# A change to a kernel

A Trainium2 kernel in Tile for eight cores. Each change is traced through the code before it is run; then its result is given, and at the end why.

## The reference

~~~python
import jax, jax.numpy as jnp
from jax import lax
import numpy as np
D_MODEL = 1024
BATCH = 1
SEQ = 512
DEPTH = 2
GRID_W = 64
CTX_LEN = 256
N_HEADS = 16
HEAD_DIM = D_MODEL // N_HEADS
NA_ROWS = 8
NA_COLS = 16
CONV_WIDTH = 3
FFN_HIDDEN = -(-8 * D_MODEL // (3 * 256)) * 256
EPS = 1e-6
NEG_INF = -1e30
kernel_name = "hybrid_conv_natten_prefix_dit"
def _rms_norm(x, g):
    xf = x.astype(jnp.float32)
    y = xf * lax.rsqrt(jnp.mean(xf * xf, axis=-1, keepdims=True) + EPS)
    return (y * g.astype(jnp.float32)).astype(x.dtype)
def _modulate(h, shift, scale):
    return h * (1 + scale) + shift
def _swiglu(h, w_in, w_out):
    gate, up = jnp.split(h @ w_in, 2, axis=-1)
    return (jax.nn.silu(gate) * up) @ w_out
def _short_conv_mixer(h, w_in, conv_w, w_out):
    b_gate, c_gate, u = jnp.split(h @ w_in, 3, axis=-1)
    z = c_gate * u
    n = z.shape[1]
    pad = CONV_WIDTH // 2
    zp = jnp.pad(z, ((0, 0), (pad, pad), (0, 0)))
    zc = sum(conv_w[j] * zp[:, j:j + n] for j in range(CONV_WIDTH))
    return (b_gate * zc) @ w_out
def _qkv_heads(h, w_qkv, g_q, g_k):
    q, k, v = jnp.split(h @ w_qkv, 3, axis=-1)
    shp = h.shape[:-1] + (N_HEADS, HEAD_DIM)
    return _rms_norm(q.reshape(shp), g_q), _rms_norm(k.reshape(shp), g_k), v.reshape(shp)
def _neighbourhood_attention(h, hc, w_qkv, g_q, g_k, rpb, w_out, with_ctx_out):
    bsz, n, _ = h.shape
    rows = n // GRID_W
    kh = min(NA_ROWS, rows)
    scale = HEAD_DIM ** -0.5
    q, k, v = _qkv_heads(h, w_qkv, g_q, g_k)
    qc, kc, vc = _qkv_heads(hc, w_qkv, g_q, g_k)
    q_g = q.reshape(bsz, rows, GRID_W, N_HEADS, HEAD_DIM)
    k_g = k.reshape(bsz, rows, GRID_W, N_HEADS, HEAD_DIM)
    v_g = v.reshape(bsz, rows, GRID_W, N_HEADS, HEAD_DIM)
    col = jnp.arange(GRID_W)
    col_start = jnp.clip(col - NA_COLS // 2, 0, GRID_W - NA_COLS)
    col_ok = (col[None, :] >= col_start[:, None]) & (col[None, :] < col_start[:, None] + NA_COLS)
    dc = jnp.clip(col[None, :] - col[:, None] + NA_COLS - 1, 0, 2 * NA_COLS - 2)
    def row_block(r):
        r_start = jnp.clip(r - kh // 2, 0, rows - kh)
        q_r = lax.dynamic_index_in_dim(q_g, r, axis=1, keepdims=False)
        k_r = lax.dynamic_slice_in_dim(k_g, r_start, kh, axis=1)
        v_r = lax.dynamic_slice_in_dim(v_g, r_start, kh, axis=1)
        dr = r_start + jnp.arange(kh) - r + NA_ROWS - 1
        bias = rpb[:, dr][:, :, dc].astype(jnp.float32)
        bias = jnp.where(col_ok[None, None], bias, NEG_INF).transpose(0, 2, 1, 3)
        s_win = jnp.einsum('bqhd,brkhd->bhqrk', q_r, k_r,
                           preferred_element_type=jnp.float32) * scale + bias[None]
        s_ctx = jnp.einsum('bqhd,bchd->bhqc', q_r, kc,
                           preferred_element_type=jnp.float32) * scale
        s = jnp.concatenate([s_win.reshape(bsz, N_HEADS, GRID_W, kh * GRID_W), s_ctx], axis=-1)
        p = jax.nn.softmax(s, axis=-1).astype(v.dtype)
        p_win = p[..., :kh * GRID_W].reshape(bsz, N_HEADS, GRID_W, kh, GRID_W)
        p_ctx = p[..., kh * GRID_W:]
        return (jnp.einsum('bhqrk,brkhd->bqhd', p_win, v_r)
                + jnp.einsum('bhqc,bchd->bqhd', p_ctx, vc))
    o = lax.map(row_block, jnp.arange(rows))
    o = jnp.moveaxis(o, 0, 1).reshape(bsz, n, D_MODEL)
    y = o @ w_out
    if not with_ctx_out:
        return y, None
    sc = jnp.einsum('bqhd,bkhd->bhqk', qc, kc, preferred_element_type=jnp.float32) * scale
    pc = jax.nn.softmax(sc, axis=-1).astype(vc.dtype)
    oc = jnp.einsum('bhqk,bkhd->bqhd', pc, vc).reshape(bsz, hc.shape[1], D_MODEL)
    return y, oc @ w_out
def setup_float32(seed: int = 0) -> dict:
    key = jax.random.key(0)
    ks = jax.random.split(key, 18)
    D = D_MODEL
    n_conv = (DEPTH + 1) // 2
    n_attn = DEPTH // 2
    def nrm(k, shape):
        return jax.random.normal(k, shape, jnp.float32)
    def lin(k, shape, fan_in, gain=1.0):
        return nrm(k, shape) * (gain * fan_in ** -0.5)
    def norm_gain(k, shape):
        return 1.0 + 0.05 * nrm(k, shape)
    return {
        "x": nrm(ks[0], (BATCH, SEQ, D)),
        "c": nrm(ks[1], (BATCH, D)),
        "ctx": nrm(ks[2], (BATCH, CTX_LEN, D)),
        "c_ctx": nrm(ks[3], (D,)),
        "w_ada": lin(ks[4], (DEPTH, D, 6 * D), D, 0.5),
        "b_ada": 0.02 * nrm(ks[5], (DEPTH, 6 * D)),
        "norm_mix": norm_gain(ks[6], (DEPTH, D)),
        "norm_ffn": norm_gain(ks[7], (DEPTH, D)),
        "conv_w_in": lin(ks[8], (n_conv, D, 3 * D), D),
        "conv_w": lin(ks[9], (n_conv, CONV_WIDTH, D), CONV_WIDTH),
        "conv_w_out": lin(ks[10], (n_conv, D, D), D),
        "attn_w_qkv": lin(ks[11], (n_attn, D, 3 * D), D),
        "attn_q_norm": norm_gain(ks[12], (n_attn, HEAD_DIM)),
        "attn_k_norm": norm_gain(ks[13], (n_attn, HEAD_DIM)),
        "attn_rpb": 0.02 * nrm(ks[14], (n_attn, N_HEADS, 2 * NA_ROWS - 1, 2 * NA_COLS - 1)),
        "attn_w_out": lin(ks[15], (n_attn, D, D), D),
        "ffn_w_in": lin(ks[16], (DEPTH, D, 2 * FFN_HIDDEN), D),
        "ffn_w_out": lin(ks[17], (DEPTH, FFN_HIDDEN, D), FFN_HIDDEN),
    }
def reference_float32(x, c, ctx, c_ctx, w_ada, b_ada, norm_mix, norm_ffn,
              conv_w_in, conv_w, conv_w_out,
              attn_w_qkv, attn_q_norm, attn_k_norm, attn_rpb, attn_w_out,
              ffn_w_in, ffn_w_out):
    for i in range(DEPTH):
        update_ctx = i < DEPTH - 1
        j = i // 2
        mod = jax.nn.silu(c) @ w_ada[i] + b_ada[i]
        mod_c = jax.nn.silu(c_ctx) @ w_ada[i] + b_ada[i]
        sh1, sc1, g1, sh2, sc2, g2 = jnp.split(mod[:, None, :], 6, axis=-1)
        sh1c, sc1c, g1c, sh2c, sc2c, g2c = jnp.split(mod_c, 6, axis=-1)
        h = _modulate(_rms_norm(x, norm_mix[i]), sh1, sc1)
        hc = _modulate(_rms_norm(ctx, norm_mix[i]), sh1c, sc1c)
        if i % 2 == 0:
            y = _short_conv_mixer(h, conv_w_in[j], conv_w[j], conv_w_out[j])
            yc = _short_conv_mixer(hc, conv_w_in[j], conv_w[j], conv_w_out[j]) if update_ctx else None
        else:
            y, yc = _neighbourhood_attention(h, hc, attn_w_qkv[j], attn_q_norm[j], attn_k_norm[j],
                                             attn_rpb[j], attn_w_out[j], update_ctx)
        x = x + g1 * y
        x = x + g2 * _swiglu(_modulate(_rms_norm(x, norm_ffn[i]), sh2, sc2), ffn_w_in[i], ffn_w_out[i])
        if update_ctx:
            ctx = ctx + g1c * yc
            ctx = ctx + g2c * _swiglu(_modulate(_rms_norm(ctx, norm_ffn[i]), sh2c, sc2c),
                                      ffn_w_in[i], ffn_w_out[i])
    return x
_drawn_inputs = setup_float32
def setup_float32(seed=0):
    import zlib
    import numpy as np
    out = dict(_drawn_inputs(seed))
    spreads = {}
    factors = {'ctx': 2.89, 'norm_ffn': 2.809, 'attn_q_norm': 8.0, 'attn_k_norm': 8.0, 'attn_rpb': 200.0}
    for name, (base, spread) in spreads.items():
        noise = np.random.default_rng([zlib.crc32(name.encode()), seed]).standard_normal(out[name].shape)
        drawn = base * np.exp(spread * noise) if base else spread * noise
        out[name] = __import__('jax').numpy.asarray(drawn.astype(out[name].dtype))
    for name, factor in factors.items():
        out[name] = (out[name] * factor).astype(out[name].dtype)
    return out
def setup_inputs():
    return {k: jnp.asarray(v).astype(jnp.bfloat16) for k, v in setup_float32(0).items()}
def reference(**inputs):
    out = reference_float32(**{k: v.astype(jnp.float32) for k, v in inputs.items()})
    return jax.tree.map(lambda v: v.astype(jnp.bfloat16), out)
~~~

## The kernel

This version passes the check below. Parts that the changes do not touch are left out, as marked.

~~~python
from concourse import mybir
import concourse.bass as bass
from concourse.masks import make_identity
AF = mybir.ActivationFunctionType
ALU = mybir.AluOpType
AX = mybir.AxisListType
BF = mybir.dt.bfloat16
F32 = mybir.dt.float32
ALL = ("core_a", "core_b", "hbm")
GROUPS = [list(range(8))]
EPS = 1e-6
NEG = -1e30
D = 1024
HID = 2816
HS = HID // 8
def input_shard_spec():
    return {
        "c": (None, ALL),
        "c_ctx": (ALL,),
        "w_ada": (None, ALL, None),
        "conv_w": (None, None, ALL),
        "conv_w_out": (None, None, ALL),
        "attn_rpb": (None, ALL, None, None),
        "attn_w_out": (None, None, ALL),
        "ffn_w_out": (None, ALL, None),
    }
def kernel(tc, ins, outs):
# ... lines 28 to 30 left out
    with ExitStack() as es:
        sb = es.enter_context(tc.sbuf_pool(name="sb", bufs=1))
        wk = es.enter_context(tc.sbuf_pool(name="wk", bufs=2))
        pp = es.enter_context(tc.psum_pool(name="pp", bufs=6))
        pa = es.enter_context(tc.psum_pool(name="pa", bufs=2))
        def big():
            return pp.tile([128, 512], F32, name="mm")
        def aux(dt=F32):
            return pa.tile([128, 512 if dt == F32 else 1024], dt, name="aux" if dt == F32 else "auxb", tag="aux")
        def pers(shape, dt, name, tag=None):
            return sb.tile(shape, dt, name=name, tag=tag or name)
        ET = mybir.EngineType
# ... lines 43 to 45 left out
        CH = ["A", "B", "C"]
        PW = 262
# ... lines 48 to 55 left out
        oall = {"B": zall["A"], "C": zall["B"]}
        h3all = {"B": h1all["A"], "C": h1all["B"]}
        rs1 = {"B": rs0["A"], "C": rs0["B"]}
        fin = {"B": zall["C"], "C": rs0["C"]}
# ... lines 60 to 63 left out
        def send(dst, src, **kw):
            s = cc.sems[semi[0]]
            semi[0] += 1
            inc = cc.remote_dma_broadcast_einops(dst, src, remote_sem=s, **kw)
            cc.wait_inc(s, inc, acquire=[dst])
        AG = "R p f -> S p R f"
        A2A = "R p S f -> S p R f"
        SYNC = mybir.DependencyInfo(mybir.DependencyClass.Sync, mybir.DependencyReason.DATA)
        gate_on = [None]
        def gate(ins):
            gate_on[0] = ins
        def load(dst, src):
            i = nc.sync.dma_start(out=dst, in_=src)
            if gate_on[0] is not None:
                tc.add_manual_dep(i.ins, gate_on[0].ins.name, SYNC, reason="dma pacing")
                gate_on[0] = None
            return i
# ... lines 81 to 84 left out
        xtok = pers([96, 1024], BF, "xtok")
        wci = pers([128, 8, 3, 128], BF, "wci")
        xown = pers([128, 6, 128], BF, "xown")
        wco = pers([128, 8, 128], BF, "wco")
# ... lines 89 to 97 left out
        def load_wada(l, qs):
            for q in qs:
                load(wada[l][:, 1024 * q:1024 * q + 1024], ins["w_ada"][l, :, 1024 * q:1024 * q + 1024])
        def load_wco(q):
            load(wco[:, 4 * q:4 * q + 4], ins["conv_w_out"][0, 512 * q:512 * q + 512].rearrange("(k p) c -> p k c", p=128))
        def load_wci(j):
            for q in range(2):
                load(wci[:, 4 * q:4 * q + 4, j, :],
                     ins["conv_w_in"][0, 512 * q:512 * q + 512, bass.ds(pid_sp * 128 + j * 1024, 128)].rearrange("(k p) c -> p k c", p=128))
        load_wada(0, (0,))
# ... lines 108 to 117 left out
        def load_wfi(l, qs):
            if len(wfi) <= l:
                wfi.append(pers([128, 8, 2, HS], BF, "wfi%d" % l, tag="wfi"))
            for q in qs:
                for g in range(2):
                    load(wfi[l][:, 2 * q:2 * q + 2, g, :],
                         ins["ffn_w_in"][l, 256 * q:256 * q + 256, bass.ds(pid_sp * HS + g * HID, HS)].rearrange("(k p) c -> p k c", p=128))
        def load_wfo(l):
            wo = pers([128, 3, D], BF, "wfo%d" % l, tag="wfo")
            for k in range(2):
                load(wo[:, k, :], ins["ffn_w_out"][l, 128 * k:128 * k + 128, :])
            load(wo[0:96, 2, :], ins["ffn_w_out"][l, 256:352, :])
            wfo.append(wo)
        ident = pers([128, 128], BF, "ident")
        make_identity(nc, ident[:])
        identf = pers([128, 128], F32, "identf")
        ones = pers([128, 128], BF, "ones")
        nc.vector.memset(ones[:], 1.0)
        epst = pers([128, 1], F32, "epst")
        nc.vector.memset(epst[:], EPS)
        mhalf = pers([128, 4], F32, "mhalf")
        nc.vector.memset(mhalf[:], -0.5)
        bd = pers([128, 128], BF, "bd")
        sc = pers([128, 2], BF, "silc")
        ce = pers([128, 2], F32, "ce")
# ... lines 143 to 147 left out
        def ada(l, blocks):
            ps = aux()
            for i, b in enumerate(blocks):
                nc.tensor.matmul(ps[:, 2 * i:2 * i + 2], wada[l][:, 128 * b:128 * b + 128], sc[:], start=True, stop=True)
            return ps
        ss = pers([96, 2], F32, "ss")
        jk1 = wk.tile([96, 512], BF, name="jk1", bufs=1)
        jk2 = wk.tile([96, 512], BF, name="jk2", bufs=1)
        nc.scalar.activation(jk1[:], xtok[:, 0:512], AF.Square, accum_out=ss[:, 0:1])
        nc.vector.scalar_tensor_tensor(out=jk2[:], in0=xtok[:, 512:1024], scalar=1.0, in1=xtok[:, 512:1024], op0=ALU.mult, op1=ALU.mult, accum_out=ss[:, 1:2])
        sst = pers([96, 1], F32, "sst")
        nc.vector.tensor_add(sst[:], ss[:, 0:1], ss[:, 1:2])
# ... lines 160 to 163 left out
        ps = ada(0, range(16))
# ... lines 165 to 168 left out
        nc.vector.tensor_scalar_mul(dgx[:], ident[0:96, 0:96], rst[:])
        ptx = [big() for _ in range(2)]
        for k in range(8):
            nc.tensor.matmul(ptx[k // 4][:, 96 * (k % 4):96 * (k % 4) + 96], xtok[:, 128 * k:128 * k + 128], dgx[:], start=True, stop=True)
        xs = pers([128, 3, 8, 32], BF, "xs")
        ptv = [p_[:, 0:384].rearrange("p (k c) -> p k c", c=96) for p_ in ptx]
# ... lines 175 to 177 left out
        def send_x(t):
            send(xall[CH[t]].rearrange("p r k c -> p r (k c)"), xs[:, t].rearrange("p k c -> p (k c)"), repeat=AG)
# ... lines 180 to 182 left out
        PB = pers([128, 128], F32, "PB")
        nc.vector.tensor_copy(PB[:], psb[:, 0:128])
        def warm(n, src=None):
            w_ = aux()
            for _ in range(n):
                nc.tensor.matmul(w_[:], ones[:], src if src is not None else wci[:].rearrange("p k j c -> p (k j c)")[:, 0:512], start=True, stop=True)
        warm(5, wada[0][:, 0:512])
        mod0 = pers([128, 16, 2], F32, "mod0")
        nc.vector.tensor_reduce(out=mod0[:].rearrange("p b c -> p (b c)"), in_=modr0[:].rearrange("p r f -> p f r"), axis=AX.X, op=ALU.add)
        nc.vector.tensor_add(mod0[:], mod0[:], PB[:, 0:16].unsqueeze(2).to_broadcast([128, 16, 2]))
        sA = pers([128, 8, 2], F32, "sA")
        nc.vector.scalar_tensor_tensor(out=sA[:], in0=mod0[:, 8:16, :], scalar=1.0, in1=PB[:, 96:104].unsqueeze(2).to_broadcast([128, 8, 2]), op0=ALU.add, op1=ALU.mult)
        for k in range(8):
            src = ptv[k // 4][:, k % 4, 32:96].rearrange("p (t c) -> p t c", c=32)
            if k < 4:
                nc.vector.tensor_scalar(out=xs[:, 1:3, k, :], in0=src, scalar1=sA[:, k, 0:1], scalar2=mod0[:, k, 0:1], op0=ALU.mult, op1=ALU.add)
            else:
                gx = nc.scalar.activation(xs[:, 1:3, k, :], src, AF.Identity, bias=mod0[:, k, 0:1], scale=sA[:, k, 0:1])
# ... lines 201 to 207 left out
        for k in range(8):
            if k % 3 == 2:
                nc.scalar.activation(xa[:, :, k, :], xa[:, :, k, :], AF.Identity, bias=mod0[:, k, 1:2], scale=sA[:, k, 1:2])
            else:
                nc.vector.tensor_scalar(out=xa[:, :, k, :], in0=xa[:, :, k, :], scalar1=sA[:, k, 1:2], scalar2=mod0[:, k, 1:2], op0=ALU.mult, op1=ALU.add)
        J = pers([31, 55], BF, "J")
        nc.gpsimd.memset(J[:], 0.0)
# ... lines 215 to 219 left out
        def keep_ge(ap, n, step, base, cm):
            nc.gpsimd.affine_select(out=ap, in_=ap, pattern=[[step, n]], compare_op=ALU.is_ge, fill=NEG, base=base, channel_multiplier=cm)
# ... lines 222 to 227 left out
        def tok_rc(ap):
            return ap.rearrange("p (r c) -> p r c", c=32)
        def tok_cr(ap):
            return ap.rearrange("p (c r) -> p r c", r=8)
# ... lines 232 to 236 left out
        def zview(ch, s):
            if ch == "A":
                return zt["A"][:, s:s + 256].rearrange("p (r c) -> p r c", c=32)
            o = 32 if ch == "C" else 0
            return zt["X"][:, s:s + 512].rearrange("p (r c) -> p r c", c=64)[:, :, o:o + 32]
        def conv_mm(ch, j):
            p_ = big()
            for k in range(8):
                nc.tensor.matmul(p_[:, 0:256], wci[:, k, j, :], xall[ch][:, :, k, :], start=(k == 0), stop=(k == 7))
            return p_
        def conv_cu(ch):
            pu = conv_mm(ch, 2)
            u = wk.tile([128, 256], F32, name="u")
            nc.scalar.copy(u[:], pu[:, 0:256])
            pc = conv_mm(ch, 1)
            nc.vector.tensor_mul(zview(ch, 1), tok_rc(pc[:, 0:256]), tok_rc(u[:]))
        def conv_b(ch):
            a = wk.tile([128, 256], F32, name="za")
            nc.scalar.mul(tok_rc(a[:]), zview(ch, 1), cw[:, 1:2])
            a2 = wk.tile([128, 256], F32, name="za2")
            nc.vector.scalar_tensor_tensor(out=tok_rc(a2[:]), in0=zview(ch, 0), scalar=cw[:, 0:1], in1=tok_rc(a[:]), op0=ALU.mult, op1=ALU.add)
            a3 = wk.tile([128, 256], F32, name="za3")
            nc.vector.scalar_tensor_tensor(out=tok_rc(a3[:]), in0=zview(ch, 2), scalar=cw[:, 2:3], in1=tok_rc(a2[:]), op0=ALU.mult, op1=ALU.add)
            pb = conv_mm(ch, 0)
            zs = pers([128, 256], BF, "zs" + ch)
# ... lines 262 to 270 left out
        def norm_a(x1, s_ap, sh_ap, nm):
            pay = pers([128, PW], BF, "pay" + nm)
            sq = wk.tile([128, 256], BF, name="sq")
            nc.scalar.activation(sq[:], x1, AF.Square)
            nc.vector.tensor_scalar_mul(pay[:, 0:256], x1, s_ap)
            nc.vector.tensor_copy(pay[:, 256:257], sh_ap)
            nc.vector.memset(pay[:, 257:258], 0.0)
            return pay, sq
        def norm_b(ps_, dst, after=None):
            pay, sq = ps_
            ps = aux()
            for t in range(2):
                nc.tensor.matmul(ps[:, t:t + 1], sq[:, 128 * t:128 * t + 128], ones[:, 0:1], start=True, stop=True)
            nc.vector.tensor_copy(pay[:, 258:260], ps[:, 0:2])
            g_ = nc.vector.tensor_sub(pay[:, 260:262], ps[:, 0:2], pay[:, 258:260])
            send(dst[:], pay[:], repeat=AG)
            if after:
                gate(g_)
                after()
        def rn_a(all_):
            ms = wk.tile([128, 2], F32, name="ms")
            nc.vector.tensor_reduce(out=ms[:], in_=all_[:, :, 258:262].rearrange("p r (l t) -> p t r l", l=2), axis=AX.XY, op=ALU.add)
            ms2 = wk.tile([128, 2], F32, name="ms2")
            nc.vector.tensor_scalar(out=ms2[:], in0=ms[:], scalar1=1.0 / D, scalar2=EPS, op0=ALU.mult, op1=ALU.add)
            r_ = wk.tile([128, 2], F32, name="r_")
            nc.gpsimd.tensor_tensor(out=r_[:], in0=ms2[:], in1=mhalf[:, 0:2], op=ALU.pow)
            return r_
        def rn_d(r_):
            dd = wk.tile([128, 256], BF, name="dd")
            for t in range(2):
                nc.vector.tensor_scalar_mul(dd[:, 128 * t:128 * t + 128], ident[:], r_[:, t:t + 1])
            return dd
        def rn_b(dd):
            ps = aux()
            nc.tensor.matmul(ps[:, 0:256], ones[:], dd[:], start=True, stop=True)
            rb = wk.tile([128, 256], F32, name="rb")
            nc.scalar.copy(rb[:], ps[:, 0:256])
            return rb
        def own_mod(recv, l, j0, nj):
            m = pers([128, nj, 2], F32, "om%d_%d" % (l, j0))
            nc.vector.tensor_reduce(out=m[:].rearrange("p b c -> p (b c)"), in_=recv[:].rearrange("p r f -> p f r"), axis=AX.X, op=ALU.add)
            n_ = min(nj, 6)
            nc.vector.tensor_add(m[:, 0:n_], m[:, 0:n_], PBo[:, 6 * l + j0:6 * l + j0 + n_].unsqueeze(2).to_broadcast([128, n_, 2]))
            if nj > 6:
                nc.vector.tensor_add(m[:, 6:7], m[:, 6:7], PBo[:, 5:6].unsqueeze(2).to_broadcast([128, 1, 2]))
            return m
        def scaled(m_ap, g_ap, nm):
            s = pers([128, 2], F32, nm)
            nc.vector.scalar_tensor_tensor(out=s[:], in0=m_ap, scalar=1.0, in1=g_ap.to_broadcast([128, 2]), op0=ALU.add, op1=ALU.mult)
            return s
        ada_ps = {}
        def ada_mm(srcs, i0, nm):
            if nm not in ada_ps:
                ada_ps[nm] = aux()
            for i, (w_, b) in enumerate(srcs):
                nc.tensor.matmul(ada_ps[nm][:, 2 * (i0 + i):2 * (i0 + i) + 2], w_[:, 128 * b:128 * b + 128], sc[:], start=True, stop=True)
        def ada_fin(nj, dst, nm):
            mp = pers([128, 8, nj, 2], F32, "mpo" + nm)
            g_ = nc.vector.tensor_copy(mp[:], ada_ps[nm][:, 0:16 * nj].rearrange("p (j s c) -> p s j c", j=nj, s=8))
            send(dst[:], mp[:].rearrange("p s j c -> p s (j c)"), rearrange=A2A)
            return g_
# ... lines 332 to 334 left out
        PC = pers([128, 35], F32, "PC")
# ... lines 336 to 355 left out
        def residual_x():
            pt = aux(BF)
            for t in range(4):
                nc.tensor.transpose(pt[:, 128 * t:128 * t + 128], xown[:, 2 + t, :], ident[:])
            for i, ch in enumerate("BC"):
                nc.scalar.copy(tok_cr(xT[ch][:]), pt[:, 0:512].rearrange("p (r c) -> p r c", c=64)[:, :, 32 * i:32 * i + 32])
        x1 = {}
        def conv_out(ch):
            who = 1 if ch == "A" else 0
            ps = big()
            for k in range(8):
                nc.tensor.matmul(ps[:, 0:256], wco[:, k, :], zall[ch][:, k, :], start=(k == 0), stop=(k == 7))
            x1[ch] = pers([128, 256], F32, "x1" + ch)
            nc.vector.scalar_tensor_tensor(out=x1[ch][:], in0=ps[:, 0:256], scalar=om0[:, 0, who:who + 1], in1=xT[ch][:], op0=ALU.mult, op1=ALU.add)
            return norm_a(x1[ch][:], s2_0[:, who:who + 1], om0[:, 1, who:who + 1], "1" + ch)
        Rb = pers([31, 30], BF, "Rb")
        gG = pers([128, 1], F32, "gG")
        U = pers([16, 40, 30], BF, "U")
        TB = pers([16, 15, 2, 80], BF, "TB")
        SEG = {}
        tb_ops = []
        def u_mm(g):
            d0, nd = ((0, 16), (16, 16), (32, 8))[g]
            pu = big()
            for i in range(nd):
                d = d0 + i - 8
                s0 = 31 - d
                nc.tensor.matmul(pu[0:16, 30 * i:30 * i + 30], J[:, s0:s0 + 16], Rb[:], start=True, stop=True)
            nc.scalar.copy(U[:, d0:d0 + nd, :].rearrange("p d f -> p (d f)"), pu[0:16, 0:30 * nd])
        o = 0
# ... lines 386 to 391 left out
        def tb(n):
            for _ in range(n):
                d, w, M, h, o = tb_ops.pop(0)
                uin = U[:, d + 8:d + 8 + w, :].rearrange("p w (h a) -> p h a w", h=2)
                nc.gpsimd.tensor_tensor(out=TB[:, :, h, o:o + w], in0=uin[:, h], in1=M.unsqueeze(1).to_broadcast([16, 15, w]), op=ALU.add)
        wada.append(pers([128, 6144], BF, "wada1", tag="wada"))
        def load_w1a():
            load(w5[:], ins["w_ada"][0, :, 5120:6144])
            load_wada(1, range(6))
# ... lines 401 to 404 left out
        residual_x()
        norm_b(nA, h1all["A"], lambda: (load_wfi(0, (2, 3)), load_wfo(0)))
        u_mm(2)
        warm(2)
        nB = conv_out("B")
        nc.vector.memset(bd[:], 0.0)
        nc.vector.memset(bd[0:64, 0:64], 1.0)
        nc.vector.memset(bd[64:128, 64:128], 1.0)
        nc.vector.tensor_copy(identf[:], ident[:])
        nc.vector.scalar_tensor_tensor(out=gG[:], in0=PC[:, 30:31], scalar=0.125, in1=PC[:, 31:32], op0=ALU.mult, op1=ALU.mult)
        nC = conv_out("C")
        norm_b(nB, h1all["B"], lambda: load_w1a())
        nc.scalar.preload_act_table_set("silu_and_others")
        wqkv = pers([128, 8, 3, 128], BF, "wqkv", tag="wqkv")
        wao = pers([128, 8, 128], BF, "wao", tag="wao")
        def load_wqkv():
            for j in (1, 2, 0):
                for q in range(2):
                    load(wqkv[:, 4 * q:4 * q + 4, j, :],
                         ins["attn_w_qkv"][0, 512 * q:512 * q + 512, bass.ds(pid_sp * 128 + j * 1024, 128)].rearrange("(k p) c -> p k c", p=128))
        def load_wao():
            for q in range(2):
                load(wao[:, 4 * q:4 * q + 4], ins["attn_w_out"][0, 512 * q:512 * q + 512].rearrange("(k p) c -> p k c", p=128))
        KT = ((0, 128), (128, 128), (256, 96))
        def ffn(l, all_, dst, hooks, rb=None, late=False, out_phase=None):
            def hook(n):
                for f in hooks.get(n, ()):
                    f()
            hid = wk.tile([128, 3, 256], BF, name="hid", bufs=2)
            if rb is None:
                r_ = rn_a(all_)
            else:
                rb = rb()
            for m, (o, n) in enumerate(KT):
                pg, pu = big(), big()
                for ks in ((range(4), range(4, 6), range(6, 8)) if late and m == 0 else (range(8),)):
                    for p_, g in ((pg, 0), (pu, 1)):
                        for k in ks:
                            nc.tensor.matmul(p_[0:n, 0:257], wfi[l][:, k, g, o:o + n], all_[:, k, 0:257], start=(k == 0), stop=(k == 7))
                if rb is None:
                    rb = rn_b(rn_d(r_))
                bg = wk.tile([128, 2], F32, name="bg", bufs=4)
                nc.vector.tensor_copy(bg[0:n, 0:1], pg[0:n, 256:257])
                tg = wk.tile([128, 256], F32, name="tg")
                nc.vector.tensor_mul(tg[0:n, :], pg[0:n, 0:256], rb[0:n, :])
                sg = wk.tile([128, 256], F32, name="sg")
                nc.scalar.activation(sg[0:n, :], tg[0:n, :], AF.Silu, bias=bg[0:n, 0:1])
                nc.vector.tensor_copy(bg[0:n, 1:2], pu[0:n, 256:257])
                tu = wk.tile([128, 256], F32, name="tu")
                nc.vector.tensor_mul(tu[0:n, :], pu[0:n, 0:256], rb[0:n, :])
                nc.vector.scalar_tensor_tensor(out=hid[0:n, m, :], in0=tu[0:n, :], scalar=bg[0:n, 1:2], in1=sg[0:n, :], op0=ALU.add, op1=ALU.mult)
                hook("m%d" % m)
            if out_phase:
                return out_phase(hid)
            part = wk.tile([128, 8, 256], BF, name="part", bufs=2)
            pso = {}
            def o_mm(mp, mm, ks):
                if mp not in pso:
                    pso[mp] = big()
                m = 2 * mp + mm
                for k in ks:
                    n = KT[k][1]
                    nc.tensor.matmul(pso[mp][:, 256 * mm:256 * mm + 256], wfo[l][0:n, k, 128 * m:128 * m + 128], hid[0:n, k, :], start=(k == 0), stop=(k == 2))
            def o_ev(mp):
                eng = nc.scalar.copy if mp % 2 == 0 else nc.vector.tensor_copy
                return eng(part[:, 2 * mp:2 * mp + 2, :].rearrange("p a f -> p (a f)"), pso[mp][:])
            for mp in range(4):
                o_mm(mp, 0, (0, 1))
# ... lines 473 to 480 left out
            gate_on[0] = None
        def ffn_sum(rs, g_ap, xin, xout):
            ps = big()
            for r in range(8):
                nc.tensor.matmul(ps[:, 0:256], ident[:], rs[:, r, :], start=(r == 0), stop=(r == 7))
            nc.vector.scalar_tensor_tensor(out=xout, in0=ps[:, 0:256], scalar=g_ap, in1=xin, op0=ALU.mult, op1=ALU.add)
        x2 = {c: pers([128, 256], F32, "x2" + c) for c in CH}
        m1 = {}
        nrm = {}
        def sum2_a(ch):
            who = 1 if ch == "A" else 0
            ffn_sum(rs0[ch], m1["om"][:, 6, who:who + 1], x1[ch][:], x2[ch][:])
            nrm["2" + ch] = norm_a(x2[ch][:], m1["s1"][:, who:who + 1], m1["om"][:, 0, who:who + 1], "2" + ch)
        def sum2_b(ch):
            norm_b(nrm["2" + ch], h2all[ch], load_ffn1 if ch == "C" else None)
        def load_ffn1():
            load_wfi(1, range(4))
            load_wfo(1)
        def mods1():
            om = m1["om"] = own_mod(modr2, 1, 0, 7)
            m1["s1"] = scaled(om[:, 1, :], PBo[:, 13:14], "s1_1")
            m1["s2"] = scaled(om[:, 4, :], PBo[:, 15:16], "s2_1")
        rn = {}
        def pre_a(nm, all_):
            return lambda: rn.__setitem__(nm, rn_a(all_))
        def pre_d(nm):
            return lambda: rn.__setitem__(nm, rn_d(rn[nm]))
        def pre_b(nm):
            return lambda: rn.__setitem__(nm, rn_b(rn[nm]))
        a1 = [(wada[1], b) for b in range(48)] + [(w5, b) for b in range(8)]
        a1o = list(range(56))
        def ada1(lo, hi):
            return lambda: ada_mm(a1[lo:hi], lo, "1")
        ffn(0, h1all["A"], rs0["A"], {"m0": [lambda: norm_b(nC, h1all["C"]), pre_a("1B", h1all["B"]), lambda: tb(2)],
                                      "m1": [pre_d("1B"), lambda: tb(2)],
                                      "m2": [pre_b("1B"), ada1(48, 56), ada1(0, 8)],
                                      "o0": [ada1(8, 24)], "o1": [ada1(24, 40), lambda: tb(2)], "o2": [ada1(40, 48)], "o3": [lambda: ada_fin(7, modr2, "1")], "end": [load_wqkv]}, late=True)
        ffn(0, h1all["B"], rs0["B"], {"m0": [lambda: tb(2), pre_a("1C", h1all["C"])], "m1": [pre_d("1C"), mods1, lambda: sum2_a("A"), lambda: tb(2)],
                                      "m2": [pre_b("1C"), lambda: sum2_b("A"), lambda: tb(2)], "end": [load_wao]}, rb=lambda: rn["1B"])
        Bias = pers([128, 8, 2, 80], BF, "Bias")
        for r in range(8):
            nc.sync.dma_start(out=Bias[16 * r:16 * r + 16, :, :, :], in_=TB[:, 7 - r:15 - r, :, :])
        ffn(0, h1all["C"], rs0["C"], {"m0": [pre_a("A", h2all["A"])], "m1": [lambda: sum2_a("B"), pre_d("A")], "m2": [lambda: sum2_b("B"), pre_b("A")]}, rb=lambda: rn["1C"])
        nc.scalar.preload_act_table_set("natural_log_exp_and_others")
        qn = pers([128, 512], BF, "qn")
        kn = pers([128, 512], BF, "kn")
        knc = pers([128, 256], BF, "knc")
        vT = pers([128, 512], BF, "vT")
        vTc = pers([128, 256], BF, "vTc")
        OFF = {"A": 0, "B": 0, "C": 256}
        pj = {}
        rbs = {}
        tt = {}
        sqq = {}
        def q_mm(ch, j):
            ps = pj[j] = big()
            for k in range(8):
                nc.tensor.matmul(ps[:, 0:257], wqkv[:, k, j, :], h2all[ch][:, k, 0:257], start=(k == 0), stop=(k == 7))
        def q_t(ch, j):
            ps = pj[j]
            rb = rbs[ch]
            bq = wk.tile([128, 1], F32, name="bq", bufs=6)
            nc.vector.tensor_copy(bq[:], ps[:, 256:257])
            t = wk.tile([128, 256], F32, name="qt", bufs=4)
            nc.vector.tensor_mul(t[:], ps[:, 0:256], rb[:])
            if j == 2:
                dst = vTc[:] if ch == "A" else vT[:, OFF[ch]:OFF[ch] + 256]
                nc.vector.tensor_scalar_add(dst, t[:], bq[:])
                return
            sq = wk.tile([128, 256], BF, name="sqq", bufs=3)
            nc.scalar.activation(sq[:], t[:], AF.Square, bias=bq[:])
            tt[j] = (t, bq, sq)
            if j == 0:
                tt["q2"] = wk.tile([128, 256], F32, name="qt2", bufs=1)
                nc.vector.tensor_scalar(out=tt["q2"][:], in0=t[:], scalar1=bq[:], scalar2=gG[:, 0:1], op0=ALU.add, op1=ALU.mult)
        rqs = {}
        def q_n1(ch, j):
            p2 = aux()
            nc.tensor.matmul(p2[:, 0:256], bd[:], tt[j][2][:], start=True, stop=True)
            ln = wk.tile([128, 256], F32, name="ln")
            nc.scalar.activation(ln[:], p2[:, 0:256], AF.Ln, bias=epst[:], scale=1.0 / 64)
            rq = rqs[j] = wk.tile([128, 256], F32, name="rq")
            nc.scalar.activation(rq[:], ln[:], AF.Exp, scale=-0.5)
        def q_n2(ch, j):
            off = OFF[ch]
            t, bq, _ = tt[j]
            r_ = rqs[j]
            if j == 1:
                dst = knc[:] if ch == "A" else kn[:, off:off + 256]
                nc.vector.scalar_tensor_tensor(out=dst, in0=t[:], scalar=bq[:], in1=r_[:], op0=ALU.add, op1=ALU.mult)
            else:
                nc.vector.tensor_mul(qn[:, off:off + 256].rearrange("p (j r c) -> p j r c", j=2, r=8),
                                     tt["q2"][:].rearrange("p (j c r) -> p j r c", j=2, r=8), r_[:].rearrange("p (j c r) -> p j r c", j=2, r=8))
        V = pers([128, 7, 128], BF, "V")
        BLK = ((0, 64), (64, 128), (192, 128), (320, 128), (448, 64))
        def v_blk(bs):
            pt = aux(BF)
            for i, b in enumerate(bs):
                o, n = BLK[b] if b < 5 else (128 * (b - 5), 128)
                nc.tensor.transpose(pt[0:n, 128 * i:128 * i + 128], (vT if b < 5 else vTc)[:, o:o + n], ident[:])
            for i, b in enumerate(bs):
                n = BLK[b][1] if b < 5 else 128
                nc.vector.tensor_copy(V[0:n, b, :], pt[0:n, 128 * i:128 * i + 128])
        opay = {c: pers([128, 256], BF, "opay" + c) for c in "BC"}
        st = {}
        def att_s(j, h):
            hs = slice(64 * h, 64 * h + 64)
            ps = big()
            off = 0
            offs = []
            lq = qn[hs, 128 * j:128 * j + 128]
            nc.tensor.matmul(ps[:, 0:256], lq, knc[hs, :], start=True, stop=True)
            offs = [(0, 128, 5), (128, 128, 6)]
            off = 256
            for bi in ((1, 0) if j == 0 else (0, 1)):
                b = j + bi
                c0, n = BLK[b]
                so, sw = SEG[("0ii3"[j], bi)]
                nc.tensor.matmul(ps[:, off:off + n], lq, kn[hs, c0:c0 + n], start=True, stop=False)
                nc.tensor.matmul(ps[:, off:off + n], ident[:], Bias[:, :, h, so:so + sw].rearrange("p r w -> p w r"), start=False, stop=True)
                offs.append((off, n, b))
                off += n
            nm = wk.tile([128, 1], F32, name="nm", bufs=4)
            nc.vector.tensor_reduce(out=nm[:], in_=ps[:, 0:off], axis=AX.X, op=ALU.max, negate=True)
            st[j, h] = (ps, nm, offs, off)
        def att_e(j, h):
            ps, nm, offs, nt = st[j, h]
            P = wk.tile([128, 512], BF, name="P", bufs=4)
            sm = wk.tile([128, 1], F32, name="sm", bufs=4)
            nc.scalar.activation(P[:, 0:nt], ps[:, 0:nt], AF.Exp, bias=nm[:], accum_out=sm[:])
            st[j, h] = (P, sm, offs)
        def att_t(j, h, eng=0):
            P, sm, offs = st[j, h]
            pT = pp.tile([128, 1024], BF, name="pT", tag="mm")
            for i, (o, n, b) in enumerate(offs):
                nc.tensor.transpose(pT[0:n, 128 * i:128 * i + 128], P[:, o:o + n], ident[:])
            PT = wk.tile([128, 512], BF, name="PT", bufs=3)
            cp = nc.vector.tensor_copy if eng else nc.scalar.copy
            if offs[3][1] == 128:
                cp(PT[:], pT[:, 0:512])
            else:
                cp(PT[:, 0:384], pT[:, 0:384])
                cp(PT[0:64, 384:512], pT[0:64, 384:512])
            st[j, h] = (PT, sm, offs)
        po = {}
        def att_o(j, h):
            hs = slice(64 * h, 64 * h + 64)
            PT, sm, offs = st[j, h]
            if h == 0:
                po[j] = (big(), wk.tile([128, 128], BF, name="ob"))
            pq, ob = po[j]
            for i, (o, n, b) in enumerate(offs):
                nc.tensor.matmul(pq[:, hs], PT[0:n, 128 * i:128 * i + 128], V[0:n, b, hs], start=(i == 0), stop=(i == 3))
            rc = wk.tile([128, 1], F32, name="rc", bufs=4)
            nc.vector.reciprocal(rc[:], sm[:])
            nc.vector.tensor_scalar_mul(ob[:, hs], pq[:, hs], rc[:])
        def att_f(j):
            ob = po[j][1]
            pf = aux(BF)
            nc.tensor.transpose(pf[:, 0:128], ob[:], ident[:])
            c = "BC"[j // 2]
            nc.vector.tensor_copy(opay[c][:, 128 * (j % 2):128 * (j % 2) + 128].rearrange("p (c r) -> p r c", r=8),
                                  pf[:, 0:128].rearrange("p (r c) -> p r c", c=16))
            if j % 2 == 1:
                send(oall[c][:], opay[c][:], repeat=AG)
        rbs["A"] = rn["A"]
        q_mm("A", 1)
        q_mm("A", 2)
        q_t("A", 1)
        pre_a("B", h2all["B"])()
        q_t("A", 2)
        q_mm("B", 1)
        q_n1("A", 1)
        pre_d("B")()
        q_mm("B", 0)
        rbs["B"] = rn_b(rn["B"])
        q_n2("A", 1)
        q_t("B", 1)
        sum2_a("C")
        q_mm("B", 2)
        q_n1("B", 1)
        sum2_b("C")
        q_t("B", 0)
        warm(3)
        v_blk((5, 6))
        q_n1("B", 0)
        q_t("B", 2)
        q_n2("B", 1)
        warm(2)
        v_blk((0, 1))
        q_n2("B", 0)
        pre_a("C", h2all["C"])()
        q_mm("C", 1)
        att_s(0, 0)
        att_e(0, 0)
        pre_d("C")()
        att_s(0, 1)
        rbs["C"] = rn_b(rn["C"])
        att_e(0, 1)
        q_mm("C", 2)
        q_t("C", 1)
        q_n1("C", 1)
        att_t(0, 0)
        q_t("C", 2)
        q_mm("C", 0)
        q_n2("C", 1)
        att_t(0, 1)
        att_o(0, 0)
        q_t("C", 0)
        att_s(1, 0)
        att_e(1, 0)
        att_o(0, 1)
        q_n1("C", 0)
        att_s(1, 1)
        v_blk((2, 3, 4))
        att_e(1, 1)
        q_n2("C", 0)
        att_f(0)
        x3 = {}
        def attn_out(c):
            ps = big()
            for k in range(8):
                nc.tensor.matmul(ps[:, 0:256], wao[:, k, :], oall[c][:, k, :], start=(k == 0), stop=(k == 7))
            x3[c] = pers([128, 256], F32, "x3" + c)
            nc.vector.scalar_tensor_tensor(out=x3[c][:], in0=ps[:, 0:256], scalar=m1["om"][:, 2, 0:1], in1=x2[c][:], op0=ALU.mult, op1=ALU.add)
            nrm["3" + c] = norm_a(x3[c][:], m1["s2"][:, 0:1], m1["om"][:, 3, 0:1], "3" + c)
        order = [(j, h) for j in range(1, 4) for h in range(2)]
        n_it = len(order)
        for i in range(n_it + 2):
            if i + 2 < n_it:
                att_s(*order[i + 2])
            if i < n_it:
                warm(1)
                att_t(*order[i], eng=(i % 3 == 2))
            if i + 2 < n_it:
                att_e(*order[i + 2])
            if i == 5:
                attn_out("B")
            if 1 <= i <= n_it:
                att_o(*order[i - 1])
            if i == n_it:
                norm_b(nrm["3B"], h3all["B"])
            if i in (3, 5, 7):
                att_f(order[i - 2][0])
        warm(10)
        nc.scalar.preload_act_table_set("silu_and_others")
        x4 = {c: pers([128, 256], F32, "x4" + c) for c in "BC"}
        og = out[0].rearrange("(r c) d -> c r d", c=64)
        def fin_a(c):
            ffn_sum(rs1[c], m1["om"][:, 5, 0:1], x3[c][:], x4[c][:])
        def fin_b(c):
            i = "BC".index(c)
            pt = aux()
            for t in range(2):
                nc.tensor.transpose(pt[:, 128 * t:128 * t + 128], x4[c][:, 128 * t:128 * t + 128], identf[:])
            fp = pers([128, 2, 128], BF, "fp" + c)
            nc.vector.tensor_copy(fp[:].rearrange("p t f -> p (t f)"), pt[:, 0:256])
            fv = fin[c][:].rearrange("p r f -> p (r f)").rearrange("p (t r f) -> p t r f", t=2, r=8)
            send(fv, fp[:], repeat="R p t f -> S p t R f")
            for t in range(2):
                for hf in range(2):
                    eng = nc.sync if t == 0 or c == "B" else nc.scalar
                    eng.dma_start(out=og[32 * i + 16 * t + 8 * hf:32 * i + 16 * t + 8 * hf + 8], in_=fv[64 * hf:64 * hf + 64, t].rearrange("p r f -> p (r f)"))
        xtr = pers([128, 2, 128], F32, "xtr")
        grow = pers([128, 128], F32, "grow")
        def tail_prep():
            onesf = wk.tile([128, 128], F32, name="onesf", bufs=1)
            nc.gpsimd.memset(onesf[:], 1.0)
            dgf = wk.tile([128, 128], F32, name="dgf", bufs=1)
            nc.vector.tensor_scalar_mul(dgf[:], identf[:], m1["om"][:, 5, 0:1])
            pt = aux()
            for t in range(2):
                nc.tensor.transpose(pt[:, 128 * t:128 * t + 128], x3["C"][:, 128 * t:128 * t + 128], identf[:])
            nc.tensor.matmul(pt[:, 256:384], onesf[:], dgf[:], start=True, stop=True)
            nc.vector.tensor_copy(xtr[:].rearrange("p t f -> p (t f)"), pt[:, 0:256])
            nc.vector.tensor_copy(grow[:], pt[:, 256:384])
        def half(t_, t):
            return t_[:].rearrange("p r f -> p (r f)")[:, 1024 * t:1024 * t + 1024].rearrange("p (r f) -> p r f", r=8)
        def out_phase(hid):
            pb = {(t, h): None for t in range(2) for h in range(2)}
            def mm(t, h, ks):
                if pb[t, h] is None:
                    pb[t, h] = big()
                for k in ks:
                    n = KT[k][1]
                    nc.tensor.matmul(pb[t, h][:], hid[0:n, k, 128 * t:128 * t + 128], wfo[1][0:n, k, 512 * h:512 * h + 512], start=(k == 0), stop=(k == 2))
            def ev(t):
                part = pers([128, 8, 128], BF, "tp%d" % t)
                pf = part[:].rearrange("p s f -> p (s f)")
                nc.scalar.copy(pf[:, 0:512], pb[t, 0][:])
                nc.vector.tensor_copy(pf[:, 512:1024], pb[t, 1][:])
                send(half(rs1["C"], t), part[:], rearrange=A2A)
            mm(0, 0, (0, 1))
            mm(0, 1, (0, 1))
            mm(1, 0, (0, 1))
            mm(0, 0, (2,))
            mm(0, 1, (2,))
            ev(0)
            mm(1, 1, (0, 1))
            mm(1, 0, (2,))
            mm(1, 1, (2,))
            ev(1)
            warm(6)
            for t in range(2):
                ps = big()
                rs = half(rs1["C"], t)
                for r in range(8):
                    nc.tensor.matmul(ps[:, 0:128], ident[:], rs[:, r, :], start=(r == 0), stop=(r == 7))
                tm = wk.tile([128, 128], F32, name="tm")
# ... lines 790 to 793 left out
                send(fv, fp[:], repeat=AG)
                for hf, eng in enumerate((nc.sync, nc.scalar)):
                    c0 = 32 + 16 * t + 8 * hf
                    eng.dma_start(out=og[c0:c0 + 8], in_=fv[64 * hf:64 * hf + 64].rearrange("p r f -> p (r f)"))
        ffn(1, h3all["B"], rs1["B"], {"m0": [lambda: attn_out("C")], "m1": [lambda: norm_b(nrm["3C"], h3all["C"])], "m2": [tail_prep],
                                      "o1": [pre_a("3C", h3all["C"])], "o2": [pre_d("3C")], "o3": [pre_b("3C")]})
        ffn(1, h3all["C"], None, rb=lambda: rn["3C"], hooks={"m1": [lambda: fin_a("B")], "m2": [lambda: fin_b("B")]}, out_phase=out_phase)
~~~

## The check

Each version is built for the chip and then run in the instruction-level simulator with its race detector on. The run must end, and the outputs must be finite and agree with the reference within bounds. A version can fail by a data race, a semaphore race, a deadlock, NaN or inf, wrong values, a read of memory that it has not written, or a refusal by the build. The simulator fills memory that was never written with NaN and refuses most reads of bytes that still belong to an earlier tile. Tile gives a tile its slot at its first write; tiles of one tag take their slots in the order in which the code first writes them, while other ready work may be reordered; a deadlock over slots is found when the kernel is built.

## Change 1, to the kernel above

~~~diff
--- before.py
+++ after.py
@@ -532,9 +532,11 @@
         rbs = {}
         tt = {}
         sqq = {}
-        def q_mm(ch, j):
-            ps = pj[j] = big()
-            for k in range(8):
+        def q_mm(ch, j, ks=range(8)):
+            if ks[0] == 0:
+                pj[j] = big()
+            ps = pj[j]
+            for k in ks:
                 nc.tensor.matmul(ps[:, 0:257], wqkv[:, k, j, :], h2all[ch][:, k, 0:257], start=(k == 0), stop=(k == 7))
         def q_t(ch, j):
             ps = pj[j]
@@ -549,22 +551,23 @@
                 return
             sq = wk.tile([128, 256], BF, name="sqq", bufs=3)
             nc.scalar.activation(sq[:], t[:], AF.Square, bias=bq[:])
-            tt[j] = (t, bq, sq)
-            if j == 0:
-                tt["q2"] = wk.tile([128, 256], F32, name="qt2", bufs=1)
-                nc.vector.tensor_scalar(out=tt["q2"][:], in0=t[:], scalar1=bq[:], scalar2=gG[:, 0:1], op0=ALU.add, op1=ALU.mult)
+            tt[ch, j] = (t, bq, sq)
+        def q_q2(ch):
+            t, bq, _ = tt[ch, 0]
+            tt["q2"] = wk.tile([128, 256], F32, name="qt2", bufs=1)
+            nc.vector.tensor_scalar(out=tt["q2"][:], in0=t[:], scalar1=bq[:], scalar2=gG[:, 0:1], op0=ALU.add, op1=ALU.mult)
         rqs = {}
         def q_n1(ch, j):
             p2 = aux()
-            nc.tensor.matmul(p2[:, 0:256], bd[:], tt[j][2][:], start=True, stop=True)
+            nc.tensor.matmul(p2[:, 0:256], bd[:], tt[ch, j][2][:], start=True, stop=True)
             ln = wk.tile([128, 256], F32, name="ln")
             nc.scalar.activation(ln[:], p2[:, 0:256], AF.Ln, bias=epst[:], scale=1.0 / 64)
-            rq = rqs[j] = wk.tile([128, 256], F32, name="rq")
+            rq = rqs[ch, j] = wk.tile([128, 256], F32, name="rq")
             nc.scalar.activation(rq[:], ln[:], AF.Exp, scale=-0.5)
         def q_n2(ch, j):
             off = OFF[ch]
-            t, bq, _ = tt[j]
-            r_ = rqs[j]
+            t, bq, _ = tt[ch, j]
+            r_ = rqs[ch, j]
             if j == 1:
                 dst = knc[:] if ch == "A" else kn[:, off:off + 256]
                 nc.vector.scalar_tensor_tensor(out=dst, in0=t[:], scalar=bq[:], in1=r_[:], op0=ALU.add, op1=ALU.mult)
@@ -583,9 +586,11 @@
                 nc.vector.tensor_copy(V[0:n, b, :], pt[0:n, 128 * i:128 * i + 128])
         opay = {c: pers([128, 256], BF, "opay" + c) for c in "BC"}
         st = {}
-        def att_s(j, h):
+        def att_s(j, h, w=0):
             hs = slice(64 * h, 64 * h + 64)
             ps = big()
+            for _ in range(w):
+                nc.tensor.matmul(ps[:], ones[:], wci[:].rearrange("p k j c -> p (k j c)")[:, 0:512], start=True, stop=True)
             off = 0
             offs = []
             lq = qn[hs, 128 * j:128 * j + 128]
@@ -649,53 +654,56 @@
         q_t("A", 1)
         pre_a("B", h2all["B"])()
         q_t("A", 2)
+        pre_d("B")()
         q_mm("B", 1)
+        q_mm("B", 0, range(4))
+        rbs["B"] = rn_b(rn["B"])
         q_n1("A", 1)
-        pre_d("B")()
-        q_mm("B", 0)
-        rbs["B"] = rn_b(rn["B"])
-        q_n2("A", 1)
         q_t("B", 1)
         sum2_a("C")
-        q_mm("B", 2)
+        q_mm("B", 0, range(4, 8))
+        q_n2("A", 1)
         q_n1("B", 1)
+        q_t("B", 0)
+        q_mm("B", 2, range(4))
         sum2_b("C")
-        q_t("B", 0)
-        warm(3)
+        q_mm("B", 2, range(4, 8))
+        q_q2("B")
+        q_n2("B", 1)
         v_blk((5, 6))
         q_n1("B", 0)
         q_t("B", 2)
-        q_n2("B", 1)
-        warm(2)
+        q_n2("B", 0)
         v_blk((0, 1))
-        q_n2("B", 0)
         pre_a("C", h2all["C"])()
+        att_s(0, 0, w=2)
+        att_e(0, 0)
+        att_s(0, 1)
+        pre_d("C")()
         q_mm("C", 1)
-        att_s(0, 0)
-        att_e(0, 0)
-        pre_d("C")()
-        att_s(0, 1)
+        att_e(0, 1)
+        q_mm("C", 2, range(4))
         rbs["C"] = rn_b(rn["C"])
-        att_e(0, 1)
-        q_mm("C", 2)
+        q_mm("C", 2, range(4, 8))
         q_t("C", 1)
-        q_n1("C", 1)
-        att_t(0, 0)
+        att_t(0, 0, eng=1)
         q_t("C", 2)
         q_mm("C", 0)
+        q_n1("C", 1)
+        q_t("C", 0)
+        att_t(0, 1, eng=1)
+        v_blk((2, 3, 4))
         q_n2("C", 1)
-        att_t(0, 1)
         att_o(0, 0)
-        q_t("C", 0)
-        att_s(1, 0)
-        att_e(1, 0)
         att_o(0, 1)
         q_n1("C", 0)
-        att_s(1, 1)
-        v_blk((2, 3, 4))
+        q_q2("C")
+        att_s(1, 0, w=2)
+        att_e(1, 0)
+        att_f(0)
+        q_n2("C", 0)
+        att_s(1, 1, w=1)
         att_e(1, 1)
-        q_n2("C", 0)
-        att_f(0)
         x3 = {}
         def attn_out(c):
             ps = big()
@@ -708,20 +716,17 @@
         n_it = len(order)
         for i in range(n_it + 2):
             if i + 2 < n_it:
-                att_s(*order[i + 2])
+                att_s(*order[i + 2], w=1)
             if i < n_it:
-                warm(1)
-                att_t(*order[i], eng=(i % 3 == 2))
+                att_t(*order[i], eng=i % 2)
             if i + 2 < n_it:
                 att_e(*order[i + 2])
-            if i == 5:
-                attn_out("B")
             if 1 <= i <= n_it:
                 att_o(*order[i - 1])
-            if i == n_it:
-                norm_b(nrm["3B"], h3all["B"])
             if i in (3, 5, 7):
                 att_f(order[i - 2][0])
+        attn_out("B")
+        norm_b(nrm["3B"], h3all["B"])
         warm(10)
         nc.scalar.preload_act_table_set("silu_and_others")
         x4 = {c: pers([128, 256], F32, "x4" + c) for c in "BC"}
~~~

### Trace

1. Hunks in diff order.
 - `q_mm` gains `ks`; a new PSUM tile (tag "mm", pool `pp`, 6 slots) is taken only when `ks[0] == 0`.
 - `q_t` keys `tt` by `(ch, j)`; the "qt2" write (1 slot) moves into `q_q2(ch)`. `q_n1`/`q_n2` use the `(ch, j)` keys for `tt` and `rqs`.
 - `att_s` gains `w` matmuls into its own `ps[:]`, reading `ones` and `wci`.
 - The straight-line q/k/v and attention schedule is reordered; `warm(3)` and `warm(2)` go; some `att_t` use `eng=1`.
 - In the loop `warm(1)` goes, `w=1` and `eng=i % 2` come, and `attn_out("B")` and `norm_b(nrm["3B"], ...)` move after the loop, so behind the send of `oall["C"]`.

2. Split projections. `q_mm("B", 0, range(4))` has `ks[0]` = 0 and sets `pj[0]`; `q_mm("B", 0, range(4, 8))` has `ks[0]` = 4 and reuses it. `start` occurs at k=0 and `stop` at k=7, so each group has one start and one stop. Between the halves TensorE runs `rn_b`, `q_n1("A", 1)` and the `sum2_a("C")` sums. Can their `start=True` clear this group's bits? The Trainium skill's PSUM page limits the clearing to the 2 KiB bank of the output. Those outputs are other live tiles in other banks, so the partial sum survives. The splits of B2 and C2 have `sum2_b("C")` and `rn_b(rn["C"])` inside them, both on aux banks.

3. Can `pj[j]` be overwritten before its reader? `q_t("A", 1)` and `q_t("A", 2)` precede `q_mm("B", 1)` and `q_mm("B", 2, ...)`. `q_t("B", 1)` precedes `q_mm("C", 1)`; `q_t("B", 2)` precedes `q_mm("C", 2, ...)`; `q_t("B", 0)` precedes `q_mm("C", 0)`. `rbs["B"]` is set before `q_t("B", 1)`, and `rbs["C"]` before `q_t("C", 1)`. The handles are right.

4. Dictionary keys. `q_n1("A", 1)` now follows `q_mm("B", ...)`, but reads `tt["A", 1]`, stored by `q_t("A", 1)`. `q_n2("A", 1)` follows `q_t("B", 1)`; with the old key it would have taken B's tile, with the pair it takes A's. `q_n2("B", 0)` reads `tt["q2"]` from `q_q2("B")`, and `q_n2("C", 0)` that from `q_q2("C")`, which stands after it. `tt["B", 0]` is set before `q_q2("B")`. No lookup misses.

5. wk slots.
 - "qt", 4 slots, write order A1, A2, B1, B0, B2, C1, C2, C0. B2 comes after A1 is done: last reader `q_n2("A", 1)`, earlier. C1 comes after A2, read in its own `q_t`. C2 comes after B1 is done: `q_n2("B", 1)`, earlier. C0 comes after B0 is done: `q_q2("B")`, earlier.
 - "bq", 6 slots: C2 comes after A1 and C0 after A2, both done.
 - "sqq", 3 slots, order A1, B1, B0, C1, C0: C1 needs A1, read by `q_n1("A", 1)`; C0 needs B1, read by `q_n1("B", 1)`.
 - "rq", 2 slots: B0 needs A1 (`q_n2("A", 1)` precedes even `q_n1("B", 1)`); C1 needs B1, whose `q_n2` is earlier; C0 needs B0, likewise.
 - "qt2", 1 slot: C's write waits for `q_n2("B", 0)`, which depends on nothing of C.
 No release depends on a later tile of its tag.

6. Tag "mm", 6 slots, numbered from A1: A1=1, A2=2, B1=3, B0=4, sum2_a C=5, B2=6, att_s(0,0)=7, att_s(0,1)=8, C1=9, C2=10, pT(0,0)=11, C0=12, pT(0,1)=13, po0=14, att_s(1,0)=15, att_s(1,1)=16. Each comes after the last reader of the tile six before: 7 after `q_t("A", 1)`, 9 after `q_t("B", 1)`, 11 after the C sum, 12 after `q_t("B", 2)`, 13 after `att_e(0, 0)`, 14 after `att_e(0, 1)`, 15 and 16 after the `q_t` of C1 and C2. All stand earlier and do not depend on the tile waiting.

7. The loop, 8 trips.
 - i=0: att_s(2,0)=17 comes after pT(0,0) is copied; pT(1,0)=18 comes after C0, released by `q_t("C", 0)`.
 - i=1: 19 needs pT(0,1); pT(1,1)=20 needs po0, released by `att_o(0, 1)`; po1=21 needs `att_e(1, 0)`.
 - i=3: att_s(3,1)=24 comes after pT(1,0); pT(2,1)=25 after `att_e(2, 1)` of trip 1; po2=26 after pT(1,1).
 - i=5: pT(3,1)=28 comes after `att_e(3, 0)` of trip 2; po3=29 after pT(2,0).
 - i=6 runs `att_o(3, 1)`; i=7 runs `att_f(3)`.
 `attn_out("B")` takes 30 and comes after `att_e(3, 1)` of trip 3.
 "P", "sm" and "nm" with 4 slots and "PT" with 3: P(3,1) needs P(1,1), transposed in trip 1; sm(3,1) in trip 3 needs `att_o(1, 1)` of trip 2; PT(3,0) in trip 4 needs that same `att_o`. "ob": ob2 needs `att_f(0)`, ob3 in trip 5 needs `att_f(1)` of trip 3. No cycle.

8. Aux, 2 slots. `rn_b`, `q_n1`, `norm_b`, `v_blk` and `att_f` each allocate, write and are read inside one call, with readers on ScalarE or VectorE that need no later aux tile. Removing `warm` only removes tenants.

9. New matmuls in `att_s`. `ones` [128,128] and a `wci` slice [128,512], both bf16, into `ps[:]` of 512 fp32, one bank. Do the warm values leak into scores? The next matmul on columns 0:256 has `start=True`; each key block opens with `start=True` and its bias matmul adds with `start=False` on just those columns. Reads stop at `off`, at most 512, all overwritten. The skill states that matmuls complete in program order, so the write order holds. `wci` was written by `load_wci`, and `warm` already reads it late under its own tag.

10. Attention inputs. att_s(0,·) needs `knc` (`q_n2("A", 1)`), `kn` 0:192 (`q_n2("B", 1)`) and `qn` 0:128 (`q_n2("B", 0)`): all earlier. att_s(1,·) uses blocks 1 and 2, to column 320, reaching C's keys: `q_n2("C", 1)` stands before it. att_s(2,0) needs C's `qn`: `q_n2("C", 0)` precedes the loop. V: `att_o(0, 0)` uses blocks 5, 6, 1, 0, filled by two earlier `v_blk` calls; blocks 2, 3, 4 follow `q_t("C", 2)`. Nothing is read unwritten.

11. `eng=1` on j=0: `offs[3]` has n=64, so VectorE copies `pT[:, 0:384]` and `pT[0:64, 384:512]`. VectorE may read bf16 from PSUM; block 0 wrote exactly those 64 partitions, and `att_o` reads `PT[0:n]`.

12. Moved sends. Now `oall["B"]`, `oall["C"]`, then `h3all["B"]`. Each takes its own `cc.sems[semi[0]]` and all cores run one order, so indices match. Can the queue lock? `att_f(2)` and `att_f(3)` need no received `oall["B"]`, so no core withholds `oall["C"]` for it. Can `h3all["B"]`, which is `h1all["A"]`, arrive while a peer still reads it? The sender first needs every core's `oall["B"]`, which depends through `knc` on `h2all["A"]` and so on each core's finished `ffn(0, h1all["A"], ...)`. `oall["C"]` overwrites `zall["B"]`, last read by `conv_out("B")`, upstream of the same chain.

13. `sum2_b("C")` still follows `sum2_a("C")`, so `nrm["2C"]` exists; its gated loads take the "wfi" and "wfo" slots after the last layer-0 use. The printed hunks leave the left-out parts of `ffn` and `out_phase` alone.

14. Nothing found fails. The riskiest new access is the reordered reading of A's tiles in `q_n2("A", 1)` after `q_t("B", 1)`; `tt[ch, j] = (t, bq, sq)` closes it, with the four-slot count of "qt". The forecast is a pass, with leftover doubt on unseen scheduling around the moved sends.

Verdict before the run: it passes the check (chance of passing: 88 in 100).

### Result

The version passed the check.

## Why change 1 passed

A near version gave wrong values:

~~~text
AssertionError: relative error 2.186742e-01 > 2e-2
assert 0.2186742341111648 < 0.02
~~~

From that version to this one:

~~~diff
--- before.py
+++ after.py
@@ -552,7 +552,7 @@
             sq = wk.tile([128, 256], BF, name="sqq", bufs=3)
             nc.scalar.activation(sq[:], t[:], AF.Square, bias=bq[:])
-            tt[j] = (t, bq, sq)
-        def q_q2():
-            t, bq, _ = tt[0]
+            tt[ch, j] = (t, bq, sq)
+        def q_q2(ch):
+            t, bq, _ = tt[ch, 0]
             tt["q2"] = wk.tile([128, 256], F32, name="qt2", bufs=1)
             nc.vector.tensor_scalar(out=tt["q2"][:], in0=t[:], scalar1=bq[:], scalar2=gG[:, 0:1], op0=ALU.add, op1=ALU.mult)
@@ -560,13 +560,13 @@
         def q_n1(ch, j):
             p2 = aux()
-            nc.tensor.matmul(p2[:, 0:256], bd[:], tt[j][2][:], start=True, stop=True)
+            nc.tensor.matmul(p2[:, 0:256], bd[:], tt[ch, j][2][:], start=True, stop=True)
             ln = wk.tile([128, 256], F32, name="ln")
             nc.scalar.activation(ln[:], p2[:, 0:256], AF.Ln, bias=epst[:], scale=1.0 / 64)
-            rq = rqs[j] = wk.tile([128, 256], F32, name="rq")
+            rq = rqs[ch, j] = wk.tile([128, 256], F32, name="rq")
             nc.scalar.activation(rq[:], ln[:], AF.Exp, scale=-0.5)
         def q_n2(ch, j):
             off = OFF[ch]
-            t, bq, _ = tt[j]
-            r_ = rqs[j]
+            t, bq, _ = tt[ch, j]
+            r_ = rqs[ch, j]
             if j == 1:
                 dst = knc[:] if ch == "A" else kn[:, off:off + 256]
@@ -669,5 +669,5 @@
         sum2_b("C")
         q_mm("B", 2, range(4, 8))
-        q_q2()
+        q_q2("B")
         q_n2("B", 1)
         v_blk((5, 6))
@@ -698,5 +698,5 @@
         att_o(0, 1)
         q_n1("C", 0)
-        q_q2()
+        q_q2("C")
         att_s(1, 0, w=2)
         att_e(1, 0)
~~~

The order most easily broken is that of chunk A's key projection. After the change the code runs `q_mm("B", 1)`, `q_t("B", 1)` and only then `q_n2("A", 1)`, so B's tiles for j=1 exist before A's normalisation has used its own. With one Python slot per j, `q_t("B", 1)` would rebind `tt[1]`. `q_n2("A", 1)` would then build `knc` from B's `t` and `bq`, scaled by A's `rq`, which `q_n1("A", 1)` had computed earlier. The context keys would be finite but wrong.

The line `tt[ch, j] = (t, bq, sq)`, read back by `t, bq, _ = tt[ch, j]`, keeps the two apart. Tile holds A's "qt" tile in its slot until that read, and with `bufs=4` no write that stands before the read has to wait for that slot.

The near version has the single key `tt[j]` and fails with `relative error 2.186742e-01 > 2e-2`: no NaN and no race, because every access is ordered and only the handle is the wrong one. The message names no tile, but the differing lines are only the keys, and in the printed order `q_n2("A", 1)` is the one call that the single key hands another chunk's tile.

In the kernel before the change the single key was safe because `q_n2("A", 1)` stood before `q_t("B", 1)`. The deciding rule comes from the code: a closure reads the dictionary when it is called.

On a chip. No chip run of this version is shown, and a pass in the simulator leaves that open.

The trace in hindsight. The forecast was right. Step 4 decided it: it said that with the old key `q_n2("A", 1)` "would have taken B's tile", and the near version's wrong values agree. Step 5 supports it with the four "qt" slots: A1, A2, B1 and B0 fill them, and the fifth write, B2, follows `q_n2("A", 1)`. The pass also settles, for the simulator, the doubt about the moved sends in step 12 and the slot counts of steps 6 and 7.

To carry over. When calls that share a Python dictionary are reordered so that a second chunk's store comes before the first chunk's last lookup, check that the key names the chunk as well as the projection, and that the tag has slots enough for the tiles written before that lookup.
